# A change to a kernel

A Trainium2 kernel in raw Bass. Each change is traced through the code before it is run; then its result is given, and at the end why.

## The inputs

From the reference program:

~~~python
D_MODEL = 1024
BATCH = 1
SEQ = 512
DEPTH = 1
DEC_BATCH = 8
DEC_SEQ = 8
PAST_LEN = 4096
PAGE_SIZE = 128
D_MIX = D_MODEL
D_HGRN = D_MIX // 2
HGRN_HEADS = 4
HGRN_DK = D_HGRN // HGRN_HEADS
HGRN_DV = D_HGRN // HGRN_HEADS
HGRN_CHUNK = 32
D_SSM = D_MIX - D_HGRN
SSM_GROUP = 16
SSM_GROUPS = D_SSM // SSM_GROUP
SSM_STATE = 64
D_IN = 4 * D_HGRN + D_SSM
MOE_GROUPS = 4
MOE_PER_GROUP = 8
MOE_TOP_K = 2
D_EXPERT = D_MODEL // 4
EPS = 1e-6
DT_MIN = 1e-3
DT_MAX = 1e-1
MAX_REAL = -1e-4
kernel_name = 'hybrid_hgrn2_s5_hmoe_step'
~~~

The reference program's inputs, by name, type and shape:

~~~text
x_prompt: float32 [1, 512, 1024]
x_sample: float32 [8, 8, 1024]
c_prompt: float32 [1, 1024]
c_sample: float32 [8, 1024]
state_hgrn: float32 [1, 8, 4, 128, 128]
state_ssm_re: float32 [1, 8, 32, 64]
state_ssm_im: float32 [1, 8, 32, 64]
hgrn_lb_logits: float32 [2, 512]
w_ada: float32 [1, 1024, 6144]
b_ada: float32 [1, 6144]
norm_mix: float32 [1, 1024]
w_in: float32 [1, 1024, 2560]
hgrn_norm: float32 [1, 512]
ssm_a_re: float32 [1, 32, 64]
ssm_a_im: float32 [1, 32, 64]
ssm_log_dt: float32 [1, 32, 64]
ssm_b_re: float32 [1, 32, 64, 16]
ssm_b_im: float32 [1, 32, 64, 16]
ssm_c_re: float32 [1, 32, 16, 64]
ssm_c_im: float32 [1, 32, 16, 64]
ssm_d: float32 [1, 32, 16]
ssm_w_glu: float32 [1, 512, 512]
ssm_b_glu: float32 [1, 512]
ssm_norm: float32 [1, 512]
w_out: float32 [1, 1024, 1024]
norm_ffn: float32 [1, 1024]
moe_w_group: float32 [1, 1024, 4]
moe_b_group: float32 [1, 4]
moe_w_router: float32 [1, 4, 1024, 8]
moe_b_router: float32 [1, 4, 8]
moe_w_gate: float32 [1, 4, 8, 1024, 256]
moe_w_up: float32 [1, 4, 8, 1024, 256]
moe_w_down: float32 [1, 4, 8, 256, 1024]
w_ada_final: float32 [1024, 2048]
b_ada_final: float32 [2048]
norm_final: float32 [1024]
~~~

## The kernel

This version passes the check below. Parts that the changes do not touch are left out, as marked.

~~~python
from contextlib import ExitStack
import concourse.bass as bass
from concourse import mybir
F32 = mybir.dt.float32
U32 = mybir.dt.uint32
I32 = mybir.dt.int32
ALU = mybir.AluOpType
ACT = mybir.ActivationFunctionType
AX = mybir.AxisListType.X
PI = 3.141592653589793
def decoder_step(nc, a, o):
    P = 128
    D = a["x_prompt"].shape[2]
    TP = a["x_prompt"].shape[1]
    NB, TS = a["x_sample"].shape[0], a["x_sample"].shape[1]
    NS = NB * TS
    NT = TP + NS
    PT = TP // P
    TILES = PT + 1
    ROWS = [P] * PT + [NS]
    C9 = 1 + NB
    KC = D // P
    H = a["state_hgrn"].shape[2]
    DH = H * P
    CH = 32
    NCH = TP // CH
    G, NP = a["ssm_a_re"].shape[1:]
    GH = a["ssm_d"].shape[2]
    NPAIR = G // 2
    SF = G * GH // P
    L = 8
    NC = NT // L
    PC = TP // L
    NG, NE = a["moe_w_gate"].shape[1:3]
    E = NG * NE
    DE = a["moe_w_gate"].shape[4]
    EPS = 1e-6
    with ExitStack() as ctx:
        def sem(name):
            return ctx.enter_context(nc.semaphore(name))
        SLOT = KC * 512
        SLOTS = 6
        total = 53200
        sb = ctx.enter_context(nc.sbuf_tensor("sb", [P, total], F32))
        top = [SLOTS * SLOT]
        def take(n):
            top[0] += n
            assert top[0] <= total, top[0]
            return top[0] - n
        def at(off, n, rows=P):
            return sb[0:rows, off:off + n]
        def v2(off, n1, n2, rows=P):
            return at(off, n1 * n2, rows).rearrange("p (a b) -> p a b", a=n1)
        def v3(off, n1, n2, n3, rows=P):
            return at(off, n1 * n2 * n3, rows).rearrange("p (a b c) -> p a b c", a=n1, b=n2)
        slot = [at(k * SLOT, SLOT) for k in range(SLOTS)]
        EXT = 4 * SLOT
        MIXT = take(KC * NT)
        mixT = v2(MIXT, KC, NT)
        MAIN = take(0)
        F_, Q_, U_ = take(H * NT), take(H * NT), take(H * NT)
        V_, G_ = take(TILES * DH), take(TILES * DH)
        HT = take(KC * NT)
# ... lines 64 to 70 left out
        MASKP = take(P)
# ... lines 72 to 74 left out
        BIAS = take(512)
# ... lines 76 to 79 left out
        PARAMS = 80
        PROW = MIXT + 3904 + NT
# ... lines 82 to 90 left out
        oml = at(take(H), H)
        OV = top[0]
        Pw = [v2(take((L + 1) * NPAIR), L + 1, NPAIR) for _ in range(2)]
        BB = [v2(take(NPAIR * GH), NPAIR, GH) for _ in range(2)]
        CT = [v2(take(NPAIR * GH), NPAIR, GH) for _ in range(2)]
        X0 = [v2(take(NB * NPAIR), NB, NPAIR) for _ in range(2)]
        fin = [v2(take(C9 * NPAIR), C9, NPAIR) for _ in range(2)]
        PT_ = take(NPAIR * 24)
# ... lines 99 to 104 left out
        before = maskP
# ... lines 106 to 117 left out
        def rtile(n_):
            o_rt[0] += n_
            assert o_rt[0] <= rt + 600
            return o_rt[0] - n_
        RT = {}
# ... lines 123 to 135 left out
        R_ = EXT + TILES * D
        R = [v2(R_ + k * NPAIR * PC, NPAIR, PC) for k in range(2)]
# ... lines 138 to 144 left out
        AB = [v3(V_ + 1024 * k, 4, L, 2 * GH) for k in range(2)]
        Bl = [v3(V_ + 2048 + 1024 * k, 4, 2, P) for k in range(2)]
        qraw = at(V_ + 4096, NT)
        cmask = at(EXT + 4480, NT)
        CA = [v3(EXT + 1152 * k, 4, L + 1, 2 * GH) for k in range(2)]
# ... lines 150 to 152 left out
        Z_ = [v2(MIXT + 2304 + 256 * k, 4, PC) for k in range(2)]
# ... lines 154 to 159 left out
        Sr = [v2(EXT + 2560 + 512 * k, H, P) for k in range(3)]
        mtok = [at(EXT + 4096 + 512 * k, DH) for k in range(2)]
        TMP = EXT + 5120
        cum, d1, d2, Ex, Kh = [at(TMP + NT * k, NT) for k in range(5)]
        S0 = [v3(off, 4, H, P) for off in (TMP, OV)]
        Vm = v2(HT, 4, DH)
        sq1 = at(TMP + 2880, P)
        y2 = v2(HT, SF, NT)
        sqy = v2(HT + 2304, SF, NT)
        rsy = at(V_, NT)
        x = v2(MAIN, TILES, D)
        acc = v2(MAIN + TILES * D, TILES, D)
        g1b = v2(MAIN + TILES * D, 2, D)
        g2b = v2(MAIN + 2 * TILES * D, 2, D)
        sfb = v2(MAIN + 2 * TILES * D + 2 * D, 2, D)
        cfb = v2(MAIN + 2 * TILES * D + 4 * D, 2, D)
        xn2 = [at(MAIN + TILES * D + 2 * D + D * k, D) for k in range(2)]
        gffn = at(MAIN + TILES * D + 4 * D, D)
        B2b, A2b = sfb, cfb
        XG = MAIN + TILES * D
        xg = [at(XG + D * k, D) for k in range(2)]
        xT = [v2(XG + 2 * D + D * k, KC, P) for k in range(2)]
        yb = [at(MIXT + D * k, D) for k in range(2)]
        y1 = [at(D * t, D) for t in range(TILES)]
        h2T = mixT
        sg = [at(ROWS8 + 256 * k, DE) for k in range(2)]
# ... lines 186 to 188 left out
        ps = [ctx.enter_context(nc.psum_tensor(f"ps{k}", [P, 512], F32)) for k in range(8)]
        w_ada, w_fin, w_in = a["w_ada"][0], a["w_ada_final"], a["w_in"][0]
        def cols(w, j):
            return w.rearrange("(p c) n -> p c n", c=KC)[:, :, j * 512:(j + 1) * 512]
        PROJ = ["u", "f", "q", "i", "g"]
        WCOL = {"q": 0, "f": 1, "i": 2, "g": 3, "u": 4}
        ADA = [(v, h) for v in (0, 1) for h in (0, 1)]
        ADA2 = [(v, h) for v in (2, 3, 4, 5, 6, 7) for h in (0, 1)]
        ADA_S5, ADA_HGRN, ADA_ROUTER = ADA2[:6], ADA2[6:8], ADA2[8:]
        def ada_cols(v, h):
            return cols(w_ada, 2 * v + h) if v < 6 else cols(w_fin, 2 * (v - 6) + h)
# ... lines 200 to 205 left out
        GLU_PIECE = len(pieces)
# ... lines 207 to 209 left out
        N0 = len(pieces)
        assert N0 % 4 == 0
        h2_sem = [sem(f"h2_rows_out{k}") for k in range(2)]
        fin_in = [sem(f"y_rows_in{t}") for t in range(TILES)]
        landed = [sem(f"piece_landed{k}") for k in range(SLOTS)]
        SMALL = 4
        def u_offset(r, q, s):
            return uT[32 * q:32 * q + 32, r, :].rearrange("p (c a s) -> p s a c", a=2, s=4)[:, s]
        S = {n: sem(n) for n in (
            "y0_scaled", "gated", "identity", "bias_in", "fin_stored", "bc_g2", "q_ready", "cmask", "oml", "s5_ca", "ada_stored", "bc_g1", "bc_h2", "bc_fin",
            "c_in", "prm_in", "x_in", "bc_in", "small_in", "const", "const_step",
            "ada_mm", "ada_out", "csig", "cact", "ssq", "ms", "rms", "xn_ready",
            "tr_h", "h_dve", "h_act", "mod1", "act_step", "dve_step",
            "prm_exp", "prm_dve", "bc_tr", "bc_out", "proj_mm", "proj_act", "proj_dve",
            "s5_mat", "s5_tr", "s5_trout", "s5_T", "s5_Tout", "s5_U", "s5_W", "s5_X", "s5_Y", "s5_Yout", "s5_gin", "s5_g",
            "s5_fintr", "s5_finout",
            "lf", "cum_ready", "e_ready", "hprep", "kh_tr", "kh_out",
            "sc_mm", "sc_mask", "o_mm", "u_mm", "s_upd", "o_sq", "o_ms", "o_rms", "o_norm", "mix_tr", "mix_out",
            "s0_in", "vm_ready", "s0_new", "s0_out", "us_mm", "hs_out", "mod3", "ss_init", "s5_D", "s5_Up", "iota", "late_in",
# ... lines 229 to 247 left out
        ada_dram = nc.dram_tensor("conditioning_rows", [8, 1, D], F32, kind="Internal").ap()
        ada_tok = nc.dram_tensor("conditioning_of_tokens", [8, NB, TS, D], F32, kind="Internal").ap()
        h2_dram = nc.dram_tensor("h2_rows", [NT, D], F32, kind="Internal").ap()
        y_dram = nc.dram_tensor("y_rows", [2 * NT, D], F32, kind="Internal").ap()
        tab_dram = nc.dram_tensor("token_of_row", [P * E, 1], I32, kind="Internal").ap()
        NOWHERE = 1 << 20
        block = ctx.enter_context(nc.Block())
        def store_rows(eng, v, done):
            q = 32 * (v % 4)
            eng.dma_start(ada_dram[v], rows8[q:q + 1, v // 4, :]).then_inc(done, 16)
            eng.dma_start(ada_tok[v], sb[q + 1:q + C9, ROWS8 + D * (v // 4):ROWS8 + D * (v // 4 + 1)].unsqueeze(1)
                          .to_broadcast([NB, TS, D])).then_inc(done, 16)
        def token_rows(eng, v, dst, done):
            eng.dma_start(dst[:, 0, :], ada_dram[v].to_broadcast([P, D])).then_inc(done, 16)
            eng.dma_start(dst[0:NS, 1, :], ada_tok[v].rearrange("b t d -> (b t) d")).then_inc(done, 16)
        @block.sync
        def _(sp):
# ... lines 265 to 267 left out
            def expert_piece(i, k):
                half, kind = divmod(k, 3)
                for b in range(2):
                    e = i * 4 + (2 * half + (kind if kind < 2 else b))
                    src = (gsrc, usrc)[b] if kind < 2 else dsrc
                    src = src[bass.ds(e, 1)].rearrange("o p n -> (o p) n")
                    sp.dma_start(slot[k][:, b * SLOT // 2:(b + 1) * SLOT // 2], src).then_inc(landed[k], 16)
            sp.dma_start(c9[0:1, :], a["c_prompt"]).then_inc(S["c_in"], 16)
            sp.dma_start(sb[1:C9, C9IN:C9IN + D], a["c_sample"]).then_inc(S["c_in"], 16)
            for n in range(N0):
                if n == 1:
                    sp.wait_ge(S["bias_in"], 32)
                    sp.wait_ge(S["prm_in"], 16 * 7)
                if n >= 4:
# ... lines 282 to 285 left out
                else:
                    dst, src = slot[n % 4].rearrange("p (c n) -> p c n", c=KC), pieces[n]
                sp.dma_start(dst, src).then_inc(landed[n % 4], 16)
                if n == 1:
                    for t in range(TILES):
                        src = a["x_prompt"][0, t * P:(t + 1) * P, :] if t < PT else a["x_sample"].rearrange("b t d -> (b t) d")
                        sp.dma_start(xin[0:ROWS[t], t, :], src).then_inc(S["x_in"], 16)
                if n == GLU_PIECE + 2:
                    sp.wait_ge(S["hs_out"], 16)
# ... lines 295 to 301 left out
            def more_pieces(units):
                with sp.Fori(1, E // 4) as i:
                    for k in range(6):
                        if k in (2, 5):
                            sp.wait_ge(S["y_mm"], i * 4 * units + 2 * units * (k // 3 - 1))
                        else:
                            sp.wait_ge(S["gu_mm"], i * 4 * units + units * ((0, 1, 0, 2, 3)[k] - 3))
                        expert_piece(i, k)
            sp.wait_ge(S["ada_out"], 20)
            for v in (6, 7):
                store_rows(sp, v, S["fin_stored"])
            sp.wait_ge(S["fin_stored"], 16 * 4)
            sp.wait_ge(S["xn2_ready"], TILES)
            token_rows(sp, 6, sfb, S["bc_fin"])
# ... lines 316 to 323 left out
        def _(pool):
            n = [0]
            def step(ins):
                n[0] += 1
                ins.then_inc(S["const_step"], 1)
                pool.wait_ge(S["const_step"], n[0])
            pool.memset(ss, 1.0).then_inc(S["ss_init"], 1)
            step(pool.memset(ident, 0.0))
            pool.affine_select(out=ident, in_=ident, compare_op=ALU.not_equal, fill=1.0, base=0,
                               pattern=[[-1, P]], channel_multiplier=1).then_inc(S["identity"], 1)
            pool.wait_ge(S["identity"], 1)
            step(pool.memset(ones, 1.0))
            step(pool.memset(maskP, 1.0))
# ... lines 337 to 354 left out
            step(pool.memset(cmask[:, 0:TP:CH], 0.0))
            pool.memset(cmask[:, TP:NT:TS], 0.0).then_inc(S["cmask"], 1)
            pool.wait_ge(S["cmask"], 1)
            for r in range(SF):
                if r == 0:
# ... lines 360 to 363 left out
                    for q in range(4):
                        ins = pool.tensor_copy(Um[32 * s:32 * s + 32, q], u_offset(r, q, s))
                ins.then_inc(S["s5_Up"], 1)
                pool.wait_ge(S["s5_Up"], r + 1)
                if r == 1:
                    for m in range(H):
                        pool.wait_ge(S["proj_act"], 9 + m)
                        pool.tensor_tensor(qT[:, m, :], qT[:, m, :], qraw, ALU.mult).then_inc(S["q_ready"], 1)
                        pool.wait_ge(S["q_ready"], m + 1)
            pool.wait_ge(S["late_in"], 16 * (2 + NG))
            step(pool.iota(iota_i.bitcast(mybir.dt.int32), pattern=[[1, E]], base=0, channel_multiplier=0))
            pool.tensor_copy(iota, iota_i.bitcast(mybir.dt.int32)).then_inc(S["iota"], 1)
            pool.tensor_copy(wrc[:, :, 0:NG], wgrp)
            for g in range(NG):
                ins = pool.tensor_copy(wrc[:, :, NG + NE * g:NG + NE * (g + 1)], wrt[:, g])
            ins.then_inc(S["iota"], 1)
            step(pool.iota(tokid.bitcast(I32), pattern=[[P, TILES]], base=0, channel_multiplier=1))
            pool.tensor_copy(pcol, tokid.bitcast(I32)[:, 0:1]).then_inc(S["rowid"], 1)
            step(pool.iota(xix.bitcast(I32), pattern=[[0, E]], base=NOWHERE, channel_multiplier=0))
            pool.dma_start(tab_dram.rearrange("(p e) o -> p (e o)", e=E), xix.bitcast(I32)).then_inc(S["tab0"], 16)
            pool.wait_ge(S["sc_mask"], TILES)
            step(pool.memset(before, 1.0))
            pool.affine_select(out=before, in_=before, compare_op=ALU.is_gt, fill=0.0, base=0,
                               pattern=[[1, P]], channel_multiplier=-1).then_inc(S["before"], 1)
            pool.wait_ge(S["ada_out"], 16)
            for v in (2, 3, 4, 5):
                store_rows(pool, v, S["ada_stored"])
            pool.wait_ge(S["flag"], 1)
            dense = pool.value_load(flag[0:1, :].bitcast(I32), min_val=0, max_val=1)
            with pool.If(dense > 0):
                pool.wait_ge(S["tab0"], 16)
            with pool.Else():
                def at_rows(t_ap):
                    return bass.IndirectOffsetOnAxis(ap=t_ap.bitcast(U32), axis=0)
                pool.wait_ge(S["pos"], 2)
                pool.wait_ge(S["tab0"], 16)
                for t in range(TILES):
                    for k in range(2):
                        pool.indirect_dma_start(out=tab_dram, out_offset=at_rows(pos[k][0:ROWS[t], t:t + 1]),
                                                in_=tokid[0:ROWS[t], t:t + 1].bitcast(I32), in_offset=None,
                                                bounds_check=P * E - 1, oob_is_err=False).then_inc(S["tab_set"], 16)
                pool.wait_ge(S["tab_set"], 16 * 2 * TILES)
                pool.dma_start(xix.bitcast(I32), tab_dram.rearrange("(p e) o -> p (e o)", e=E)).then_inc(S["ix_in"], 16)
                pool.wait_ge(S["h2_dve"], TILES)
                pool.wait_ge(S["tr2"], 2 * TILES)
                for k in range(2):
                    ins = pool.memset(xg[k], 0.0)
                ins.then_inc(S["xg_init"], 1)
                pool.wait_ge(S["xg_init"], 1)
                pool.wait_ge(S["ix_in"], 16)
                pool.wait_ge(h2_sem[0], 16 * 3)
                pool.wait_ge(h2_sem[1], 16 * 2)
                def gather(e):
                    pool.indirect_dma_start(out=xg[e % 2], out_offset=None, in_=h2_dram,
                                            in_offset=at_rows(xix[:, e:e + 1]), bounds_check=NT - 1,
                                            oob_is_err=False).then_inc(S[f"xg{e % 2}"], 16)
                gather(0)
                gather(1)
                pool.wait_ge(S["pos"], 5)
                for e in range(-2, E):
                    if e + 4 < E:
# ... lines 425 to 441 left out
        def _(act):
            n = [0]
            def step(ins):
                n[0] += 1
                ins.then_inc(S["act_step"], 1)
                act.wait_ge(S["act_step"], n[0])
            def load_rows(r0, n_, src):
                act.dma_start(sb[r0:r0 + n_, prow_off:prow_off + P], src).then_inc(S["prm_in"], 16)
            prow_off = PROW
            load_rows(0, 8, a["hgrn_lb_logits"].rearrange("l (h p) -> (l h) p", p=P))
# ... lines 452 to 455 left out
            act.dma_start(sb[64:80, prow_off:prow_off + P].rearrange("p (s q) -> p s q", s=4),
                          a["ssm_d"][0].rearrange("(r g) h -> r (g h)", g=2).unsqueeze(1)
                          .to_broadcast([NPAIR, 4, 2 * GH])).then_inc(S["prm_in"], 16)
            act.dma_start(bias16[0:12, :], a["b_ada"].rearrange("l (j n) -> (l j) n", n=512)).then_inc(S["bias_in"], 16)
            act.dma_start(sb[12:16, BIAS:BIAS + 512],
                          a["b_ada_final"].rearrange("(j n) -> j n", n=512)).then_inc(S["bias_in"], 16)
            act.wait_ge(S["c_in"], 32)
            act.activation(c9s, c9, ACT.Sigmoid).then_inc(S["csig"], 1)
# ... lines 464 to 467 left out
            for k, name in enumerate(("ssm_c_re", "ssm_c_im")):
                src = a[name][0].rearrange("(r g) h p -> r h g p", g=2)
                for half in range(2):
                    for g in range(2):
                        act.dma_start(crow[:, 2 * k + half, g * NP:(g + 1) * NP],
                                      src[8 * half:8 * half + 8, :, g, :]).then_inc(S["bc_in"], 16)
            for k, name in enumerate(("state_ssm_re", "state_ssm_im")):
                act.dma_start(xrow[:, k, :], a[name][0].rearrange("b (r g) p -> (b r) (g p)", g=2)).then_inc(S["bc_in"], 16)
# ... lines 476 to 479 left out
            def ada_wait():
                ada_n[0] += 1
                act.wait_ge(S["ada_mm"], ada_n[0])
                return ps[(ada_n[0] - 1) % 2]
            b = ada_wait()
            act.copy(cT, b[:, 0:KC * C9].rearrange("p (c r) -> p c r", c=KC)).then_inc(S["ada_out"], 1)
            b = ada_wait()
            act.copy(prm, b[:, 0:PARAMS]).then_inc(S["ada_out"], 1)
            act.wait_ge(S["ada_out"], 2)
            act.activation(par[0], prm[:, 48:64], ACT.Exp).then_inc(S["prm_exp"], 1)
            act.wait_ge(S["prm_dve"], 1)
            act.activation(par[2], par[1], ACT.Exp).then_inc(S["prm_exp"], 1)
            act.activation(par[3], par[1], ACT.Exp, scale=float(L)).then_inc(S["prm_exp"], 1)
            act.activation(lb, par[4][:, 0:H], ACT.Exp).then_inc(S["prm_exp"], 1)
            act.activation(oml, par[4][:, H:2 * H], ACT.Exp).then_inc(S["prm_exp"], 1)
            act.wait_ge(S["prm_dve"], 2)
            act.activation(par[5], par[6], ACT.Sin).then_inc(S["prm_exp"], 1)
            act.activation(par[7], par[8], ACT.Sin).then_inc(S["prm_exp"], 1)
            def ada_row(v, h):
                bank = ada_wait()
                r = 32 * (v % 4)
                act.copy(rows8[r:r + C9, v // 4, h * 512:(h + 1) * 512], bank[r:r + C9, :]).then_inc(S["ada_out"], 1)
            def ada_col(v):
                bank = ada_wait()
                act.copy(adaT[:, v], bank[:, 0:KC * C9].rearrange("p (c r) -> p c r", c=KC)).then_inc(S["ada_out"], 1)
            for v, h in ADA:
                ada_row(v, h)
# ... lines 507 to 525 left out
            def proj_cols(unit):
# ... lines 527 to 532 left out
                if unit >= 8:
                    if unit > 8:
                        act.wait_ge(S["q_ready"], unit - 8)
                    act.activation(qraw[:, 0:TP], b0[:, :], ACT.Copy, scale=float(P) ** -0.5)
                    ins = act.activation(qraw[:, TP:NT], b1[:, 0:NS], ACT.Copy, scale=float(P) ** -0.5)
                ins.then_inc(S["proj_act"], 1)
            def proj_rows(unit):
                t, r = (unit - 12) % TILES, ROWS[(unit - 12) % TILES]
                act.wait_ge(S["proj_mm"], unit + 1)
                act.activation((V if unit < 17 else Gt)[0:r, t, :], ps[4 + unit % 4][0:r, :],
                               ACT.Copy if unit < 17 else ACT.Sigmoid).then_inc(S["proj_act"], 1)
# ... lines 544 to 552 left out
            def beside_s5(j):
                for w in beside[j]:
                    ada_row(*w) if j >= 4 else proj_cols(w)
# ... lines 556 to 591 left out
            for h in range(H):
                if h >= 1:
                    act.wait_ge(S["hprep"], h)
                act.wait_ge(S["oml"], 1)
                act.activation(d1, fT[:, h, :], ACT.Ln, scale=oml[:, h:h + 1], bias=lb[:, h:h + 1]).then_inc(S["lf"], 1)
                act.wait_ge(S["cum_ready"], h + 1)
                act.activation(Ex, cum, ACT.Exp).then_inc(S["e_ready"], 1)
# ... lines 599 to 606 left out
                act.copy(KhT[:, 0:PT, h * P:(h + 1) * P], ps[2][:, :].rearrange("p (t n) -> p t n", t=PT))
                act.copy(KhT[0:NS, PT, h * P:(h + 1) * P], ps[3][0:NS, 0:P]).then_inc(S["kh_out"], 1)
            proj_rows(21)
            act.wait_ge(S["hprep"], H)
            act.wait_ge(S["kh_tr"], H)
            def load_s0(half):
                act.dma_start(S0[half].rearrange("k b h v -> k (b h) v"),
                              a["state_hgrn"][0, 4 * half:4 * half + 4].rearrange("b h k v -> k (b h) v"))\
                   .then_inc(S["s0_in"], 16)
# ... lines 616 to 642 left out
                k2 += per[t]
                act.wait_ge(S["mix_tr"], t + 1)
                act.copy(mixT[:, 0:H, t * P:t * P + r], ps[3].rearrange("p (c t) -> p c t", c=H)[:, :, 0:r])\
                   .then_inc(S["mix_out"], 1)
            act.wait_ge(S["s0_out"], 32)
            act.dma_start(gfin, a["norm_final"].unsqueeze(0).to_broadcast([P, D])).then_inc(S["late_in"], 16)
            act.dma_start(wgrp, a["moe_w_group"][0].rearrange("(p c) g -> p c g", c=KC)).then_inc(S["late_in"], 16)
            for g in range(NG):
                act.dma_start(wrt[:, g], a["moe_w_router"][0, g].rearrange("(p c) e -> p c e", c=KC)).then_inc(S["late_in"], 16)
            for m in range(SF):
                act.wait_ge(S["glu_mm"], m + 1)
                act.activation(y2[:, m, 0:TP], ps[2 + 2 * (m % 2)][:, :], ACT.Sigmoid, bias=prm[:, 8 + m:9 + m])
                act.activation(y2[:, m, TP:NT], ps[3 + 2 * (m % 2)][:, 0:NS], ACT.Sigmoid, bias=prm[:, 8 + m:9 + m])\
                   .then_inc(S["glu_sig"], 1)
            act.wait_ge(S["glu_rt"], 1)
            act.activation(rsy, rsy, ACT.Sqrt).then_inc(S["glu_rt"], 1)
            act.wait_ge(S["glu_mix"], 1)
            act.wait_ge(S["ada_stored"], 128)
            token_rows(act, 2, g1b, S["bc_g1"])
            for t in range(TILES):
                src = a["x_prompt"][0, t * P:(t + 1) * P, :] if t < PT else a["x_sample"].rearrange("b t d -> (b t) d")
                act.dma_start(x[0:ROWS[t], t, :], src).then_inc(S["xr_in"], 16)
            act.dma_start(gffn, a["norm_ffn"].to_broadcast([P, D])).then_inc(S["gffn_in"], 16)
            token_rows(act, 4, A2b, S["bc_h2"])
            token_rows(act, 3, B2b, S["bc_h2"])
            token_rows(act, 5, g2b, S["bc_g2"])
            def late_row(v, h):
                act.wait_ge(S["ada_mm"], 17 + 2 * (v - 6) + h)
                r = 32 * (v % 4)
                act.copy(rows8[r:r + C9, v // 4, h * 512:(h + 1) * 512], ps[2 + h][r:r + C9, :]).then_inc(S["ada_out"], 1)
            for t in range(TILES):
                r = ROWS[t]
                act.wait_ge(S["x2"], t + 1)
                act.activation(xn2[t % 2][0:r, :], x[0:r, t, :], ACT.Square, accum_out=ss[0:r, t:t + 1])\
                   .then_inc(S["x2_sq"], 1)
                act.wait_ge(S["x2_ms"], t + 1)
                act.activation(rs[0:r, t:t + 1], ss[0:r, t:t + 1], ACT.Sqrt).then_inc(S["x2_rt"], 1)
                act.wait_ge(S["xn2_ready"], t + 1)
                act.dma_start(h2_dram[t * P:t * P + r, :], xn2[t % 2][0:r, :]).then_inc(h2_sem[t % 2], 16)
                if t == PT:
                    for v, h in ADA_ROUTER[:2]:
# ... lines 684 to 694 left out
            act.activation(RT["e1"], RT["dv"], ACT.Exp).then_inc(S["rt_exp2"], 1)
            act.wait_ge(S["fin_stored"], 64)
            act.wait_ge(S["ada_stored"], 128)
            act.wait_ge(S["flag"], 1)
            dense = act.value_load(flag[0:1, :].bitcast(I32), min_val=0, max_val=1)
# ... lines 700 to 702 left out
                    def gate_sigmoid(k):
                        r = ROWS[k % TILES]
                        act.wait_ge(S["gu_mm"], base + (k + 1))
                        act.activation(sg[k % 2][0:r, :], ps[k % 2][0:r, 0:DE], ACT.Sigmoid).then_inc(S["g_sig"], 1)
# ... lines 707 to 714 left out
            with act.Else():
                def turned(base, k):
                    act.wait_ge(S["xt_mm"], 2 * base + 2 * k + 2)
                    act.copy(xT[k % 2][:, 4:KC, :].rearrange("p c t -> p (c t)"), ps[1][:, :]).then_inc(S["xt_act"], 1)
                def gates(base, k):
                    act.wait_ge(S["gu_mm"], base + (k + 1))
                    act.activation(sg[k % 2], ps[2 + k % 2][:, 0:DE], ACT.Sigmoid).then_inc(S["g_sig"], 1)
# ... lines 722 to 743 left out
                for t in range(TILES):
                    r = ROWS[t]
                    act.wait_ge(fin_in[t], 32)
                    act.activation(acc[0:r, t, :], acc[0:r, t, :], ACT.Copy, scale=RT["w0"][0:r, t:t + 1])\
                        .then_inc(S["y0_scaled"], 1)
            for t in range(TILES):
                act.wait_ge(S["x3"], t + 1)
# ... lines 751 to 761 left out
        def _(dve):
            n = [0]
            def link(ins):
                n[0] += 1
                ins.then_inc(S["dve_step"], 1)
                dve.wait_ge(S["dve_step"], n[0])
            def tt(out, x0, x1, op):
                return dve.tensor_tensor(out, x0, x1, op)
            def cprod(t, ar, ai, br, bi):
                tt(t[0], ar, br, ALU.mult)
                tt(t[1], ai, bi, ALU.mult)
                tt(t[2], ar, bi, ALU.mult)
                link(tt(t[3], ai, br, ALU.mult))
            dve.wait_ge(S["csig"], 1)
            tt(c9, c9, c9s, ALU.mult).then_inc(S["cact"], 1)
            a_im = prm[:, 32:48]
            dve.wait_ge(S["ada_out"], 2)
            dve.tensor_scalar(par[9], prm[:, 16:32], -1e-4, None, ALU.min)
            link(tt(par[11][:, 0:H], prm[:, 0:H], prm[:, H:2 * H], ALU.max))
# ... lines 781 to 785 left out
            MAGIC = 12582912.0
# ... lines 787 to 794 left out
            LIM = 3.1415925
# ... lines 796 to 801 left out
            dve.tensor_scalar(noml, lb, -1.0, None, ALU.add)
            dve.tensor_scalar(oml, lb, -1.0, 1.0, ALU.mult, ALU.add).then_inc(S["oml"], 1)
            dve.memset(Pw[0][:, 0, :], 1.0)
            dve.memset(Pw[1][:, 0, :], 0.0)
# ... lines 806 to 867 left out
            def powers(X, r1, r2, idx, count, by):
                m_ = [at(t_, count * NPAIR).rearrange("p (j r) -> p j r", r=NPAIR) for t_ in tq]
                b_ = [z.unsqueeze(1).to_broadcast([P, count, NPAIR]) for z in by]
                cprod(m_, X[0][:, r1:r1 + count, :], X[1][:, r1:r1 + count, :], b_[0], b_[1])
                tt(X[0][:, idx:idx + count, :], m_[0], m_[1], ALU.subtract)
                link(tt(X[1][:, idx:idx + count, :], m_[2], m_[3], ALU.add))
# ... lines 874 to 879 left out
            RT_ = [z.rearrange("p r c -> p c r") for z in R]
# ... lines 881 to 926 left out
            for r in range(SF):
# ... lines 928 to 942 left out
                W = [ps[2 + k][:, 0:4 * NC].rearrange("p (q c) -> p q c", q=4) for k in range(2)]
# ... lines 944 to 977 left out
                link(tt(y, y, at(tq[1], NT), ALU.mult))
            dve.wait_ge(S["cmask"], 1)
            dve.wait_ge(S["q_ready"], H)
            for h in range(H):
                dve.wait_ge(S["lf"], h + 1)
# ... lines 983 to 1005 left out
            def mask(t):
                r = ROWS[t]
                dve.wait_ge(S["sc_mm"], t + 1)
                if t >= 2:
                    dve.wait_ge(S["o_mm"], t - 1)
                mk = (maskP if t < PT else maskS).unsqueeze(1).to_broadcast([r, H, r])
                tt(sT[t % 2][0:r, :, 0:r], ps[2][0:r, :].rearrange("p (h t) -> p h t", h=H)[:, :, 0:r], mk, ALU.mult)\
                    .then_inc(S["sc_mask"], 1)
            def norm_o(t):
# ... lines 1015 to 1021 left out
                for h in range(H):
                    hs = slice(h * P, (h + 1) * P)
                    ins = dve.scalar_tensor_tensor(out=mtok[t % 2][0:r, hs], in0=ps[4 + t % 2][0:r, hs], scalar=rs[0:r, h:h + 1],
                                                   in1=Gt[0:r, t, hs], op0=ALU.mult, op1=ALU.mult)
                ins.then_inc(S["o_norm"], 1)
            mask(0)
            for t in range(PT):
# ... lines 1029 to 1069 left out
            dve.wait_ge(S["glu_ss"], 1)
            dve.tensor_scalar(rsy[:, 0:TP], ps[6][:, :], 1.0 / DH, EPS, ALU.mult, ALU.add)
            dve.tensor_scalar(rsy[:, TP:NT], ps[7][:, 0:NS], 1.0 / DH, EPS, ALU.mult, ALU.add).then_inc(S["glu_rt"], 1)
            dve.wait_ge(S["glu_rt"], 2)
            link(dve.reciprocal(rsy, rsy))
            for m in range(SF):
                ins = dve.scalar_tensor_tensor(out=mixT[:, H + m, :], in0=y2[:, m, :], scalar=prm[:, 12 + m:13 + m], in1=rsy,
                                               op0=ALU.mult, op1=ALU.mult)
            ins.then_inc(S["glu_mix"], 1)
            dve.wait_ge(S["bc_h2"], 64)
            dve.wait_ge(S["bc_g1"], 32)
            dve.wait_ge(S["late_in"], 16 * (2 + NG))
            dve.wait_ge(S["xr_in"], 16 * TILES)
            dve.wait_ge(S["gffn_in"], 16)
            dve.scalar_tensor_tensor(out=A2b[:, 0, :], in0=A2b[:, 0, :], scalar=1.0, in1=gffn, op0=ALU.add, op1=ALU.mult)
            link(dve.scalar_tensor_tensor(out=A2b[0:NS, 1, :], in0=A2b[0:NS, 1, :], scalar=1.0, in1=gffn[0:NS, :],
                                          op0=ALU.add, op1=ALU.mult))
            def copy_turned(t):
                r = ROWS[t]
                dve.wait_ge(S["tr2"], 2 * t + 1)
                dve.tensor_copy(h2T[:, 0:4, t * P:t * P + r], ps[4 + 2 * (t % 2)].rearrange("p (c t) -> p c t", c=4)[:, :, 0:r])\
                    .then_inc(S["h2_dve"], 1)
            for t in range(TILES):
                r, kind = ROWS[t], int(t == PT)
                dve.wait_ge(S["wo_mm"], t + 1)
                if t >= 2:
                    dve.wait_ge(S["tr2"], 2 * (t - 1))
                    dve.wait_ge(h2_sem[t % 2], 16 * (t // 2))
                tmp = xn2[t % 2][0:r, :]
                for j in range(2):
                    js = slice(512 * j, 512 * j + 512)
                    ins = tt(tmp[:, js], ps[2 * (t % 2) + j][0:r, :], g1b[0:r, kind, js], ALU.mult)
                ins.then_inc(S["wo_t"], 1)
                dve.wait_ge(S["wo_t"], t + 1)
                tt(x[0:r, t, :], x[0:r, t, :], tmp, ALU.add).then_inc(S["x2"], 1)
                if t >= 1:
                    copy_turned(t - 1)
                dve.wait_ge(S["x2_sq"], t + 1)
                dve.tensor_scalar(ss[0:r, t:t + 1], ss[0:r, t:t + 1], 1.0 / D, EPS, ALU.mult, ALU.add).then_inc(S["x2_ms"], 1)
                dve.wait_ge(S["x2_rt"], t + 1)
                link(dve.reciprocal(rs[0:r, t:t + 1], rs[0:r, t:t + 1]))
                link(dve.scalar_tensor_tensor(out=tmp, in0=x[0:r, t, :], scalar=rs[0:r, t:t + 1], in1=A2b[0:r, kind, :],
                                              op0=ALU.mult, op1=ALU.mult))
                tt(tmp, tmp, B2b[0:r, kind, :], ALU.add).then_inc(S["xn2_ready"], 1)
            copy_turned(PT)
# ... lines 1115 to 1202 left out
            def final_gains():
                dve.wait_ge(S["bc_fin"], 64)
                dve.wait_ge(S["bc_g2"], 32)
                dve.scalar_tensor_tensor(out=cfb[:, 0, :], in0=cfb[:, 0, :], scalar=1.0, in1=gfin, op0=ALU.add, op1=ALU.mult)
                dve.scalar_tensor_tensor(out=cfb[0:NS, 1, :], in0=cfb[0:NS, 1, :], scalar=1.0, in1=gfin[0:NS, :],
                                         op0=ALU.add, op1=ALU.mult).then_inc(S["mod3"], 1)
                dve.wait_ge(S["mod3"], 1)
            dve.wait_ge(S["fin_stored"], 64)
            dve.wait_ge(S["ada_stored"], 128)
            def gate2(t):
                r, kind = ROWS[t], int(t == PT)
                tt(acc[0:r, t, :], acc[0:r, t, :], g2b[0:r, kind, :], ALU.mult).then_inc(S["gated"], 1)
                dve.wait_ge(S["gated"], t + 1)
                tt(x[0:r, t, :], x[0:r, t, :], acc[0:r, t, :], ALU.add).then_inc(S["x3"], 1)
            dense = dve.value_load(flag[0:1, :].bitcast(I32), min_val=0, max_val=1)
            with dve.If(dense > 0):
                dve.wait_ge(h2_sem[0], 16 * 3)
                dve.wait_ge(h2_sem[1], 16 * 2)
                dve.memset(at(MAIN + TILES * D, TILES * D), 0.0).then_inc(S["acc_zero"], 1)
                dve.wait_ge(S["acc_zero"], 1)
                with dve.Fori(0, E // 4) as i:
                    base = i * (4 * TILES)
                    def act_unit(k):
                        r = ROWS[k % TILES]
                        dve.wait_ge(S["g_sig"], base + (k + 1))
                        tt(aa[k % 2][0:r, :], ps[k % 2][0:r, 0:DE], sg[k % 2][0:r, :], ALU.mult).then_inc(S["gs_mul"], 1)
                        dve.wait_ge(S["gs_mul"], base + (k + 1))
                        tt(aa[k % 2][0:r, :], ps[k % 2][0:r, DE:], aa[k % 2][0:r, :], ALU.mult).then_inc(S["act_ready"], 1)
# ... lines 1231 to 1247 left out
                def turned(base, k):
                    dve.wait_ge(S["xt_mm"], 2 * base + 2 * k + 1)
                    dve.tensor_copy(xT[k % 2][:, 0:4, :].rearrange("p c t -> p (c t)"), ps[0][:, :]).then_inc(S["xt_dve"], 1)
                def acts(base, k):
                    dve.wait_ge(S["g_sig"], base + (k + 1))
                    tt(aa[k % 2], ps[2 + k % 2][:, 0:DE], sg[k % 2], ALU.mult).then_inc(S["gs_mul"], 1)
                    dve.wait_ge(S["gs_mul"], base + (k + 1))
                    tt(aa[k % 2], ps[2 + k % 2][:, DE:], aa[k % 2], ALU.mult).then_inc(S["act_ready"], 1)
                def four(base, first, last):
                    for k in range(4):
                        if not (last and k == 3):
                            acts(base, k + 1)
                        if not (last and k >= 2):
                            turned(base, k + 2)
                        dve.wait_ge(S["y_mm"], base + (k + 1))
                        if not (first and k < 2):
                            dve.wait_ge(S[f"ys{k % 2}"], base * 8 + 16 * (k // 2))
                        dve.tensor_copy(yb[k % 2][:, 512:], ps[7][:, :]).then_inc(S["yb_dve"], 1)
# ... lines 1266 to 1292 left out
            def mm(out, lhsT, rhs, start, stop):
                return pe.matmul(out, lhsT, rhs, start=start, stop=stop, skip_group_check=True)
            ada_n = [0]
            def ada_bank():
                ada_n[0] += 1
                if ada_n[0] > 2:
                    pe.wait_ge(S["ada_out"], ada_n[0] - 2)
                return ps[(ada_n[0] - 1) % 2]
            piece = [0]
            def next_piece():
                p_ = piece[0]
                piece[0] += 1
                pe.wait_ge(landed[p_ % 4], 16 * (p_ // 4 + 1))
                return slot[p_ % 4].rearrange("p (c n) -> p c n", c=KC)
# ... lines 1307 to 1317 left out
            def ada_row(v, h):
                bank = ada_bank()
                w = next_piece()
                q = 32 * (v % 4)
                for c in range(KC):
                    ins = mm(bank[q:q + C9, :], cT[:, c, :], w[:, c, :], c == 0, False)
                j = 2 * v + h
                mm(bank[q:q + C9, :], ident[0:16, j:j + 1].to_broadcast([16, C9]), bias16, False, True).then_inc(S["ada_mm"], 1)
            def ada_col(v):
                bank = ada_bank()
                pe.wait_ge(S["ada_out"], ada_n[0] - 1)
                q = 32 * (v % 4)
                for c in range(KC):
                    ins = pe.transpose(bank[:, C9 * c:C9 * (c + 1)], rows8[q:q + C9, v // 4, c:D:KC], ident[q:q + C9, q:q + C9])
                ins.then_inc(S["ada_mm"], 1)
            def turn_tile(t, src, banks, done):
                r = ROWS[t]
                for c in range(KC):
                    ins = pe.transpose(banks[c // 4][:, P * (c % 4):P * (c % 4) + r], src[0:r, c:D:KC], ident[0:r, 0:r])
                    if c % 4 == 3:
                        ins.then_inc(done, 1)
            def turn_x(t):
                pe.wait_ge(S["xn_ready"], t + 1)
                if t >= 2:
                    pe.wait_ge(S["h_dve"], t - 1)
                    pe.wait_ge(S["h_act"], t - 1)
                turn_tile(t, xin[:, t, :], (ps[2 + 2 * (t % 2)], ps[3 + 2 * (t % 2)]), S["tr_h"])
# ... lines 1345 to 1373 left out
            def proj_rows(unit):
                if unit in (12, 17):
                    w_now[0] = next_piece()
                w, t = w_now[0], (unit - 12) % TILES
                r = ROWS[t]
                if unit >= 16:
                    pe.wait_ge(S["proj_act"], unit - 3)
                if unit == 21:
                    pe.wait_ge(S["proj_dve"], 1)
                for c in range(KC):
                    ins = mm(ps[4 + unit % 4][0:r, :], hT[:, c, t * P:t * P + r], w[:, c, :], c == 0, c == KC - 1)
                ins.then_inc(S["proj_mm"], 1)
# ... lines 1386 to 1396 left out
            def beside_s5(j):
                if j == 4:
                    pe.wait_ge(S["proj_act"], 12)
                for w in beside[j]:
                    ada_row(*w) if j >= 4 else proj_cols(w)
# ... lines 1402 to 1464 left out
            def scores(t):
                r = ROWS[t]
                if t >= 1:
                    pe.wait_ge(S["sc_mask"], t)
                for h in range(H):
                    ts = slice(t * P, t * P + r)
                    ins = mm(ps[2][0:r, P * h:P * h + r], fT[:, h, ts], Qt[:, h, ts], True, True)
                ins.then_inc(S["sc_mm"], 1)
# ... lines 1473 to 1544 left out
            def out_part(t, j, cs):
                r = ROWS[t]
                for c in cs:
                    ins = mm(ps[2 * (t % 2) + j][0:r, :], mixT[:, c, t * P:t * P + r], w_out[j][:, c, :], c == 0, c == KC - 1)
                return ins
# ... lines 1550 to 1561 left out
            def out_proj(t):
                if t >= 2:
                    pe.wait_ge(S["wo_t"], t - 1)
                for j in range(2):
                    ins = out_part(t, j, range(H if t < 2 else 0, KC))
                ins.then_inc(S["wo_mm"], 1)
            def late_row(j):
                v, h = ADA_ROUTER[j]
                w = next_piece()
                if j >= 2:
                    pe.wait_ge(S["ada_out"], 16 + j - 1)
                q = 32 * (v % 4)
                for c in range(KC):
                    mm(ps[2 + h][q:q + C9, :], cT[:, c, :], w[:, c, :], c == 0, False)
                jj = 2 * v + h
                mm(ps[2 + h][q:q + C9, :], ident[0:16, jj:jj + 1].to_broadcast([16, C9]), bias16, False, True)\
                    .then_inc(S["ada_mm"], 1)
# ... lines 1579 to 1601 left out
            def ranks():
                pe.wait_ge(S["SM_ready"], 1)
                pe.wait_ge(S["before"], 1)
                for t in range(TILES + 1):
                    r = ROWS[t] if t < TILES else P
                    out = ps[1][0:r, E * t:E * (t + 1)]
                    for s in range(t):
                        ins = mm(out, ones[0:ROWS[s], 0:r], SM[0:ROWS[s], s, :], s == 0, t == TILES and s == TILES - 1)
                    if t < TILES:
                        ins = mm(out, before[0:r, 0:r], SM[0:r, t, :], t == 0, True)
                ins.then_inc(S["rank_mm"], 1)
# ... lines 1613 to 1659 left out
                def landed_at(s):
                    return (16 * (N0 // 4) if s < 4 else 0) + 32
                def turn(base, k):
                    pe.wait_ge(S[f"xg{k % 2}"], base * 8 + 16 * (k // 2 + 1))
                    if not (isinstance(base, int) and base + k == 0):
                        pe.wait_ge(S["xt_dve"], base + k)
                        pe.wait_ge(S["xt_act"], base + k)
                    turn_tile(0, xg[k % 2], (ps[0], ps[1]), S["xt_mm"])
                def gate_up(base, k):
                    s = (0, 1, 3, 4)[k % 4]
                    pe.wait_ge(landed[s], base * 8 + (32 * (k // 4) + landed_at(s)))
                    pe.wait_ge(S["xt_dve"], base + (k + 1))
                    pe.wait_ge(S["xt_act"], base + (k + 1))
                    if not (isinstance(base, int) and base + k < 2):
                        pe.wait_ge(S["act_ready"], base + (k - 1))
                    w = slot[s].rearrange("p (b c f) -> p c b f", b=2, c=KC)
                    for c in range(KC):
                        ins = mm(ps[2 + k % 2][:, :].rearrange("p (b f) -> p b f", b=2), xT[k % 2][:, c, :], w[:, c],
                                 c == 0, c == KC - 1)
                    ins.then_inc(S["gu_mm"], 1)
                def turn_act(base, k):
                    pe.wait_ge(S["act_ready"], base + (k + 1))
                    if not (isinstance(base, int) and base + k < 2):
                        pe.wait_ge(S["at_out"], base + (k - 1))
                    for f in range(2):
                        ins = pe.transpose(ps[4 + k % 2][:, P * f:P * (f + 1)], aa[k % 2][:, f:DE:2], ident)
                    ins.then_inc(S["at_mm"], 1)
                def down(base, k):
                    s = (2, 5)[k // 2]
                    pe.wait_ge(landed[s], base * 8 + landed_at(s))
                    pe.wait_ge(S["at_out"], base + (k + 1))
                    if not (isinstance(base, int) and base + k == 0):
                        pe.wait_ge(S["yb_act"], base + k)
                        pe.wait_ge(S["yb_dve"], base + k)
                    w = slot[s].rearrange("p (e c n) -> p e c n", e=2, c=2)[:, k % 2]
                    for j in range(2):
                        for f in range(2):
                            ins = mm(ps[6 + j][:, :], aT[k % 2][:, f, :], w[:, f, 512 * j:512 * j + 512], f == 0, f == 1)
                    ins.then_inc(S["y_mm"], 1)
                def four(base, last):
                    for k in range(4):
                        turn_act(base, k)
                        if not (last and k == 3):
                            gate_up(base, k + 1)
                        if not (last and k >= 2):
                            turn(base, k + 2)
                        down(base, k)
# ... lines 1707 to 1713 left out
_OUTS = [("y_prompt", (1, 512, 1024)), ("y_sample", (8, 8, 1024)), ("hgrn_prompt", (1, 1, 4, 128, 128)),
         ("ssm_re_prompt", (1, 1, 32, 64)), ("ssm_im_prompt", (1, 1, 32, 64)), ("hgrn_sample", (1, 8, 4, 128, 128)),
         ("ssm_re_sample", (1, 8, 32, 64)), ("ssm_im_sample", (1, 8, 32, 64))]
def kernel(**inputs):
# ... lines 1718 to 1723 left out
    for name, value in inputs.items():
        value = _np.ascontiguousarray(value)
        arrays[f"in_{name}"] = value
        a[name] = nc.dram_tensor(f"in_{name}", value.shape, _mybir.dt.from_np(value.dtype), kind="ExternalInput").ap()
    for name, shape in _OUTS:
        o[name] = nc.dram_tensor(f"out_{name}", shape, _mybir.dt.float32, kind="ExternalOutput").ap()
# ... lines 1730 to 1733 left out
~~~

## The check

Each version is built for the chip and then run in the instruction-level simulator with its race detector on. The run must end, and the outputs must be finite and agree with the reference within bounds. A version can fail by a data race, a semaphore race, a deadlock, NaN or inf, wrong values, a read of memory that it has not written, or a refusal by the build. The simulator fills memory that was never written with NaN and refuses most reads of bytes that still belong to an earlier tile. The race detector takes semaphore waits and drains, with what follows from them, as order. Queue order serves between TensorE's matmuls and transposes, except in the row-tile case below; on another engine it does not order a compute instruction's write after an earlier compute instruction's read, whatever the distance. It also counts as data races, when nothing orders them, two engines on one PSUM bank and 32-partition quadrant, reads included; two matmuls from different row tiles of one tiling mode into one bank and quadrant; and two Pool instructions in which different Q7 cores both read or both write the same 16 partitions, the cores being counted from each operand's start partition. A wait on an engine's compute instruction covers its earlier compute instructions. Most reads of SBUF or PSUM bytes last written under another tensor's name are refused, padding included.

## Change 1, to the kernel above

~~~diff
--- before.py
+++ after.py
@@ -166,14 +166,14 @@
         sq1 = at(TMP + 2880, P)
         y2 = v2(HT, SF, NT)
         sqy = v2(HT + 2304, SF, NT)
-        rsy = at(V_, NT)
+        rsy = at(G_ + D, NT)
         x = v2(MAIN, TILES, D)
         acc = v2(MAIN + TILES * D, TILES, D)
-        g1b = v2(MAIN + TILES * D, 2, D)
+        g1b = v2(MAIN + TILES * D + 2 * D, 2, D)
         g2b = v2(MAIN + 2 * TILES * D, 2, D)
         sfb = v2(MAIN + 2 * TILES * D + 2 * D, 2, D)
         cfb = v2(MAIN + 2 * TILES * D + 4 * D, 2, D)
-        xn2 = [at(MAIN + TILES * D + 2 * D + D * k, D) for k in range(2)]
+        xn2 = [at(MAIN + TILES * D + D * k, D) for k in range(2)]
         gffn = at(MAIN + TILES * D + 4 * D, D)
         B2b, A2b = sfb, cfb
         XG = MAIN + TILES * D
@@ -216,7 +216,7 @@
         def u_offset(r, q, s):
             return uT[32 * q:32 * q + 32, r, :].rearrange("p (c a s) -> p s a c", a=2, s=4)[:, s]
         S = {n: sem(n) for n in (
-            "y0_scaled", "gated", "identity", "bias_in", "fin_stored", "bc_g2", "q_ready", "cmask", "oml", "s5_ca", "ada_stored", "bc_g1", "bc_h2", "bc_fin",
+            "y0_scaled", "xr_last_in", "gated", "identity", "bias_in", "fin_stored", "bc_g2", "q_ready", "cmask", "oml", "s5_ca", "ada_stored", "bc_g1", "bc_h2", "bc_fin",
             "c_in", "prm_in", "x_in", "bc_in", "small_in", "const", "const_step",
             "ada_mm", "ada_out", "csig", "cact", "ssq", "ms", "rms", "xn_ready",
             "tr_h", "h_dve", "h_act", "mod1", "act_step", "dve_step",
@@ -370,6 +370,9 @@
                         pool.wait_ge(S["proj_act"], 9 + m)
                         pool.tensor_tensor(qT[:, m, :], qT[:, m, :], qraw, ALU.mult).then_inc(S["q_ready"], 1)
                         pool.wait_ge(S["q_ready"], m + 1)
+            pool.wait_ge(S["ada_out"], 16)
+            for v in (2, 3, 4, 5):
+                store_rows(pool, v, S["ada_stored"])
             pool.wait_ge(S["late_in"], 16 * (2 + NG))
             step(pool.iota(iota_i.bitcast(mybir.dt.int32), pattern=[[1, E]], base=0, channel_multiplier=0))
             pool.tensor_copy(iota, iota_i.bitcast(mybir.dt.int32)).then_inc(S["iota"], 1)
@@ -385,9 +388,6 @@
             step(pool.memset(before, 1.0))
             pool.affine_select(out=before, in_=before, compare_op=ALU.is_gt, fill=0.0, base=0,
                                pattern=[[1, P]], channel_multiplier=-1).then_inc(S["before"], 1)
-            pool.wait_ge(S["ada_out"], 16)
-            for v in (2, 3, 4, 5):
-                store_rows(pool, v, S["ada_stored"])
             pool.wait_ge(S["flag"], 1)
             dense = pool.value_load(flag[0:1, :].bitcast(I32), min_val=0, max_val=1)
             with pool.If(dense > 0):
@@ -406,13 +406,13 @@
                 pool.dma_start(xix.bitcast(I32), tab_dram.rearrange("(p e) o -> p (e o)", e=E)).then_inc(S["ix_in"], 16)
                 pool.wait_ge(S["h2_dve"], TILES)
                 pool.wait_ge(S["tr2"], 2 * TILES)
+                pool.wait_ge(h2_sem[0], 16 * 3)
+                pool.wait_ge(h2_sem[1], 16 * 2)
                 for k in range(2):
                     ins = pool.memset(xg[k], 0.0)
                 ins.then_inc(S["xg_init"], 1)
                 pool.wait_ge(S["xg_init"], 1)
                 pool.wait_ge(S["ix_in"], 16)
-                pool.wait_ge(h2_sem[0], 16 * 3)
-                pool.wait_ge(h2_sem[1], 16 * 2)
                 def gather(e):
                     pool.indirect_dma_start(out=xg[e % 2], out_offset=None, in_=h2_dram,
                                             in_offset=at_rows(xix[:, e:e + 1]), bounds_check=NT - 1,
@@ -649,6 +649,15 @@
             act.dma_start(wgrp, a["moe_w_group"][0].rearrange("(p c) g -> p c g", c=KC)).then_inc(S["late_in"], 16)
             for g in range(NG):
                 act.dma_start(wrt[:, g], a["moe_w_router"][0, g].rearrange("(p c) e -> p c e", c=KC)).then_inc(S["late_in"], 16)
+            def load_x(t):
+                src = a["x_prompt"][0, t * P:(t + 1) * P, :] if t < PT else a["x_sample"].rearrange("b t d -> (b t) d")
+                act.dma_start(x[0:ROWS[t], t, :], src).then_inc(S["xr_in" if t < PT else "xr_last_in"], 16)
+            act.wait_ge(S["ada_stored"], 128)
+            act.wait_ge(S["o_norm"], TILES)
+            token_rows(act, 2, g1b, S["bc_g1"])
+            for t in range(PT):
+                load_x(t)
+            act.dma_start(gffn, a["norm_ffn"].to_broadcast([P, D])).then_inc(S["gffn_in"], 16)
             for m in range(SF):
                 act.wait_ge(S["glu_mm"], m + 1)
                 act.activation(y2[:, m, 0:TP], ps[2 + 2 * (m % 2)][:, :], ACT.Sigmoid, bias=prm[:, 8 + m:9 + m])
@@ -657,14 +666,9 @@
             act.wait_ge(S["glu_rt"], 1)
             act.activation(rsy, rsy, ACT.Sqrt).then_inc(S["glu_rt"], 1)
             act.wait_ge(S["glu_mix"], 1)
-            act.wait_ge(S["ada_stored"], 128)
-            token_rows(act, 2, g1b, S["bc_g1"])
-            for t in range(TILES):
-                src = a["x_prompt"][0, t * P:(t + 1) * P, :] if t < PT else a["x_sample"].rearrange("b t d -> (b t) d")
-                act.dma_start(x[0:ROWS[t], t, :], src).then_inc(S["xr_in"], 16)
-            act.dma_start(gffn, a["norm_ffn"].to_broadcast([P, D])).then_inc(S["gffn_in"], 16)
             token_rows(act, 4, A2b, S["bc_h2"])
             token_rows(act, 3, B2b, S["bc_h2"])
+            load_x(PT)
             token_rows(act, 5, g2b, S["bc_g2"])
             def late_row(v, h):
                 act.wait_ge(S["ada_mm"], 17 + 2 * (v - 6) + h)
@@ -1076,14 +1080,15 @@
                 ins = dve.scalar_tensor_tensor(out=mixT[:, H + m, :], in0=y2[:, m, :], scalar=prm[:, 12 + m:13 + m], in1=rsy,
                                                op0=ALU.mult, op1=ALU.mult)
             ins.then_inc(S["glu_mix"], 1)
-            dve.wait_ge(S["bc_h2"], 64)
+            def ffn_gain():
+                dve.wait_ge(S["bc_h2"], 64)
+                dve.wait_ge(S["gffn_in"], 16)
+                dve.scalar_tensor_tensor(out=A2b[:, 0, :], in0=A2b[:, 0, :], scalar=1.0, in1=gffn, op0=ALU.add, op1=ALU.mult)
+                link(dve.scalar_tensor_tensor(out=A2b[0:NS, 1, :], in0=A2b[0:NS, 1, :], scalar=1.0, in1=gffn[0:NS, :],
+                                              op0=ALU.add, op1=ALU.mult))
             dve.wait_ge(S["bc_g1"], 32)
             dve.wait_ge(S["late_in"], 16 * (2 + NG))
-            dve.wait_ge(S["xr_in"], 16 * TILES)
-            dve.wait_ge(S["gffn_in"], 16)
-            dve.scalar_tensor_tensor(out=A2b[:, 0, :], in0=A2b[:, 0, :], scalar=1.0, in1=gffn, op0=ALU.add, op1=ALU.mult)
-            link(dve.scalar_tensor_tensor(out=A2b[0:NS, 1, :], in0=A2b[0:NS, 1, :], scalar=1.0, in1=gffn[0:NS, :],
-                                          op0=ALU.add, op1=ALU.mult))
+            dve.wait_ge(S["xr_in"], 16 * PT)
             def copy_turned(t):
                 r = ROWS[t]
                 dve.wait_ge(S["tr2"], 2 * t + 1)
@@ -1101,7 +1106,11 @@
                     ins = tt(tmp[:, js], ps[2 * (t % 2) + j][0:r, :], g1b[0:r, kind, js], ALU.mult)
                 ins.then_inc(S["wo_t"], 1)
                 dve.wait_ge(S["wo_t"], t + 1)
+                if t == PT:
+                    dve.wait_ge(S["xr_last_in"], 16)
                 tt(x[0:r, t, :], x[0:r, t, :], tmp, ALU.add).then_inc(S["x2"], 1)
+                if t == 0:
+                    ffn_gain()
                 if t >= 1:
                     copy_turned(t - 1)
                 dve.wait_ge(S["x2_sq"], t + 1)
~~~

### Trace

1. The diff, in order.
- Layout: `rsy` moves from `V_` to `G_ + D`, `g1b` up by 2D, and `xn2` down by 2D.
- New semaphore `xr_last_in`.
- Pool: `wait_ge(S["ada_out"], 16)` and four `store_rows` move ahead of the `late_in` wait. The `h2_sem` waits move ahead of the `xg` memsets.
- ACT: the `ada_stored` wait, `g1b`, `x` tiles 0..3 and `gffn` loads move before the GLU sigmoids, with a new `o_norm` wait. `x` tile 4 loads after `A2b`/`B2b`.
- DVE: `ffn_gain` moves into trip t = 0, `xr_in` is awaited at 64, and `xr_last_in` at t = 4.

2. Addresses in fp32 columns. NT = 576, TILES = 5, MIXT = 24576, MAIN = F_ = 29184, Q_ = 31488, U_ = 33792, V_ = 36096, G_ = 38656, HT = 41216, and HT ends at 45824.
- `x` tiles 0..3: 29184..33280. Tile 4: 33280..34304.
- `xn2`: 34304..36352. `g1b`: 36352..38400. `gffn`: 38400..39424.
- `rsy`: 39680..40256. `g2b`: 39424..41472. `sfb`: 41472..43520. `cfb`: 43520..45568.

The early loads touch F_, Q_ up to 33280, V_ from 36352 and G_ up to 39424. None touches U_, `y2` (from 41216) or `rsy`. The total allocation does not grow.

3. Do the early `x` loads overwrite `fT` or `qT` still being read? `scores(t)` reads `fT` and `Qt`, and the output matmuls follow. ACT now does `act.wait_ge(S["o_norm"], TILES)`. `norm_o` reads `ps[4 + t % 2]` and ends in `.then_inc(S["o_norm"], 1)`, so count 5 follows the last tile's output matmuls, and the earlier TensorE reads with them. The Pool multiply into `qT` is before `dve.wait_ge(S["q_ready"], H)`. Tile 3 ends at 33280, below U_. Closed for the printed readers.

4. Does `g1b` at 36352..38400 overwrite V while it is used? V tiles span 36096..38656. Readers are the output and state matmuls, plus whatever makes `Vm`. The output matmuls precede `o_norm` 5. `Vm` feeds the sample-state update, whose store is awaited by `act.wait_ge(S["s0_out"], 32)` just above. The exact matmul lines are left out, but no printed line reads V later.

5. `gffn` covers `Gt` tiles 0 and 1 up to 39424. The last reader is `norm_o` on DVE: `in1=Gt[0:r, t, hs]`, with the increment on the fourth head. One count per tile gives 5, and completion of that instruction covers the earlier ones. This DMA has a real ordering edge in the new wait.

6. Does `rsy` in `Gt` tile 2/3 space collide with `Gt` reads or `qraw` (40192..40768)? DVE writes it after `glu_ss`. That TensorE result consumes `sqy`, which DVE makes after the norm work; the `sqy` lines are left out, but `mix_out` already depends on every `o_norm`. `qraw` was last read by Pool at `q_ready` 4. ACT's Sqrt waits on `glu_rt` 1 and DVE's reciprocal on 2. `g2b`, which overlays `rsy`, is loaded after `glu_mix`, whose increment is on the last reader. Closed.

7. `xn2` now overlays most of U_ and 256 columns of V_. First write: trip t = 0, `tt(tmp[:, js], ...)`, after `glu_mix`. The GLU matmuls reading their input finished before `glu_sig`. DVE's own product of that input precedes `sqy` and hence `glu_ss`. Tile 4 of `x` reaches 34304, past U_'s start, and `load_x(PT)` sits after `act.wait_ge(S["glu_mix"], 1)`. The GLU input's name is in left-out lines; U_ is the only MAIN range that the early loads leave alone, which fits.

8. Counts. `xr_in` gets four DMAs = 64, and DVE waits for `16 * PT` = 64. `xr_last_in` gets 16, awaited at t = 4 before `x[0:64, 4]` is added. Both are full sums, which the Trainium skill's DMA page requires before all data can be taken as landed. `gffn_in` is 16 and `bc_h2` is 64, both awaited in `ffn_gain`.
- Trip 0: `g1b` multiply, add, `ffn_gain` with its `link`, then `A2b` is read, then `B2b`, covered by 64.
- Trip 2: `h2_sem[0]` at 16 frees `xn2[0]`, as before.
- Trip 4: `h2_sem[0]` at 32, then `xr_last_in`.

`wo_t` still orders `tmp`. Closed.

9. Deadlock? `ada_out` reaches 16 as 2 + 4 rows + 2 columns + 8 rows of v = 2..5, all before the late rows. ACT's printed code from the last `mix_out` on holds no such row before `late_row`, so all 16 are issued before its new waits. Pool needs only those and earlier Pool work, then issues 8 DMAs = 128. It no longer waits on `late_in` first, and no cycle forms. `o_norm` 5 is already implied by `mix_tr` 5, which ACT waited for in its tile loop. SP's stores wait for 20, which late rows supply. `rows8` for v = 6, 7 uses partitions 64 and 96 up, apart from v = 4, 5 at 0 and 32.

10. What did the old place of the stores order? The stores behind `ada_stored` 128 used to be issued after Pool's iota, `wrc` copies and `before`; now they are issued ahead of them. Could ACT's or DVE's loads overwrite Pool's scratch? The persistent results (`iota`, `wrc`, `tokid`, `xix`) had to survive `x`, `g1b`, `xn2`, `gffn` and `g2b` in the old code, over the same combined ranges. `wgrp`, `wrt` and `iota_i` are read only once, and their addresses are left out. If they lay in those ranges, old ordering could have hidden it, but `wgrp` and `wrt` are loaded during GLU, when U_, `y2` and `sqy` are live. The unseen addresses leave a residual risk.

11. MoE entry. `xg` is 34304..36352, exactly `xn2`, and `xT` is exactly `g1b`. Pool memsets `xg` after `tr2` 10 (TensorE reads done) and now after `h2_sem` 48 and 32: tiles 0, 2, 4 and 1, 3. So the DMAs reading `xn2` are finished. Without the moved waits this would race. `xT` writes follow `xt_mm`, behind the gathers, long after `g1b` reads. The dense path waits for both `h2_sem` before its memset.

12. No fault is established. The riskiest new access is the early DMA of `g1b` and `gffn` over V and `Gt`, closed by `act.wait_ge(S["o_norm"], TILES)`. Next is the `xg` memset over `xn2`, closed by the moved `h2_sem` waits. What remains is scratch addresses in left-out lines that lost the `ada_stored` ordering. The forecast is a pass.

Verdict before the run: it passes the check (chance of passing: 85 in 100).

### Result

The version passed the check.

## Why change 1 passed

A near version failed with a semaphore race:

~~~text
SemaphoreRace: Activation (I-1255) increments semaphore 204:xr_in from 64 to 80 and is not ordered after DVE (I-2575)'s wait for it >= 64, which can be met by Activation (I-1231) (incremented it to 16), Activation (I-1232) (incremented it to 32), Activation (I-1233) (incremented it to 48), Activation (I-1234) (incremented it to 64) and also by Activation (I-1232) (incremented it to 32), Activation (I-1233) (incremented it to 48), Activation (I-1234) (incremented it to 64) and this update: on hardware the wait may pass after either.
~~~

From that version to this one:

~~~diff
--- before.py
+++ after.py
@@ -217,5 +217,5 @@
             return uT[32 * q:32 * q + 32, r, :].rearrange("p (c a s) -> p s a c", a=2, s=4)[:, s]
         S = {n: sem(n) for n in (
-            "y0_scaled", "gated", "identity", "bias_in", "fin_stored", "bc_g2", "q_ready", "cmask", "oml", "s5_ca", "ada_stored", "bc_g1", "bc_h2", "bc_fin",
+            "y0_scaled", "xr_last_in", "gated", "identity", "bias_in", "fin_stored", "bc_g2", "q_ready", "cmask", "oml", "s5_ca", "ada_stored", "bc_g1", "bc_h2", "bc_fin",
             "c_in", "prm_in", "x_in", "bc_in", "small_in", "const", "const_step",
             "ada_mm", "ada_out", "csig", "cact", "ssq", "ms", "rms", "xn_ready",
@@ -652,5 +652,5 @@
             def load_x(t):
                 src = a["x_prompt"][0, t * P:(t + 1) * P, :] if t < PT else a["x_sample"].rearrange("b t d -> (b t) d")
-                act.dma_start(x[0:ROWS[t], t, :], src).then_inc(S["xr_in"], 16)
+                act.dma_start(x[0:ROWS[t], t, :], src).then_inc(S["xr_in" if t < PT else "xr_last_in"], 16)
             act.wait_ge(S["ada_stored"], 128)
             act.wait_ge(S["o_norm"], TILES)
@@ -1108,5 +1108,5 @@
                 dve.wait_ge(S["wo_t"], t + 1)
                 if t == PT:
-                    dve.wait_ge(S["xr_in"], 16 * TILES)
+                    dve.wait_ge(S["xr_last_in"], 16)
                 tt(x[0:r, t, :], x[0:r, t, :], tmp, ALU.add).then_inc(S["x2"], 1)
                 if t == 0:
~~~

The place that could most easily have broken is DVE's early wait on the `x` loads. Change 1 starts trip 0 once tiles 0 to 3 are in, while tile 4 is loaded later by `load_x(PT)`, after `act.wait_ge(S["glu_mix"], 1)`. DVE raises `glu_mix` before it reaches `dve.wait_ge(S["xr_in"], 16 * PT)`, so nothing orders the fifth load after that wait, and ACT waits for none of the first four loads' increments before it issues the fifth.

The near version put all five loads on `xr_in`. Its message says this: Activation (I-1255) takes `xr_in` from 64 to 80 and is not ordered after DVE (I-2575)'s wait for 64, which that update could help meet. I-1255 is likely tile 4's load.

The passing line is `.then_inc(S["xr_in" if t < PT else "xr_last_in"], 16)`. Now `xr_in` receives exactly 4 × 16 = 64, so its wait needs every one of those increments. Tile 4 has its own `dve.wait_ge(S["xr_last_in"], 16)` before the add at `t == PT`.

The deciding rule is in the message: a wait that different increments can meet, because one of them is ordered neither after the wait nor after the increments it counted, is a race. The Trainium skill's DMA page gives the chip's ground: DMAs sharing a semaphore can fill one another's count from early engine completions. The near version on a chip is not run.

The trace in hindsight. The forecast was right. Step 8 decided it: it counted four DMAs = 64 on `xr_in` and 16 on `xr_last_in`, but never asked what a fifth increment on `xr_in` would do, and step 12 ranked other accesses as the riskiest.

Step 7 is false in "U_ is the only MAIN range that the early loads leave alone": they also leave HT, 41216 to 45824, untouched.

Steps 4, 6, 7, 9 and 10 rested in part on left-out lines: readers of V, the `sqy` lines, the GLU input's name, the two columns in the `ada_out` count, and the scratch addresses. The pass settles for the checker that the moved stores and early loads hit no unordered scratch; it settles nothing about the chip.

To carry over. When a wait for a group of DMA loads is lowered to cover only the first ones, check that no later load increments the same semaphore without being ordered after that wait or after the increments that it counts; otherwise give the later load its own semaphore.
